# A change to a kernel

A Trainium2 kernel in raw Bass. Each change is traced through the code before it is run; then its result is given, and at the end why.

## The inputs

From the reference program:

~~~python
D_MODEL = 1024
BATCH = 1
SEQ = 512
DEPTH = 1
DEC_BATCH = 8
DEC_SEQ = 8
PAST_LEN = 2048
PAGE_SIZE = 128
HEAD_DIM = 64
D_ATTN = D_MODEL // 2
N_HEADS = D_ATTN // HEAD_DIM
N_KV_HEADS = N_HEADS // 4
GQA_GROUP = N_HEADS // N_KV_HEADS
KV_DIM = N_KV_HEADS * HEAD_DIM
N_BRANCH = 3
CMP_LEN = 32
CMP_STRIDE = 16
CMP_HIDDEN = HEAD_DIM
SEL_BLOCK = 64
N_SEL = 16
WINDOW = 512
ROT_DIM = HEAD_DIM // 4
ROPE_THETA = 500000.0
D_CONV = D_MODEL - D_ATTN
CONV_W = 3
D_MIX = D_ATTN + D_CONV
D_FF = ((8 * D_MODEL + 3 * 256 - 1) // (3 * 256)) * 256
N_IN = D_ATTN + 2 * N_BRANCH * KV_DIM + N_BRANCH * N_HEADS + 3 * D_CONV
Q_BLOCK = 64
EPS = 1e-6
NEG_INF = -1e30
SEL_BONUS = 1e3
kernel_name = 'hymba_nsa_shortconv_adaln_step'
~~~

The reference program's inputs, by name, type and shape:

~~~text
x_prompt: float32 [1, 512, 1024]
x_sample: float32 [8, 8, 1024]
cache_k_cmp: float32 [1, 160, 128, 2, 64]
cache_v_cmp: float32 [1, 160, 128, 2, 64]
cache_k_slc: float32 [1, 160, 128, 2, 64]
cache_v_slc: float32 [1, 160, 128, 2, 64]
state_k_win: float32 [1, 8, 512, 2, 64]
state_v_win: float32 [1, 8, 512, 2, 64]
state_conv: float32 [1, 8, 2, 512]
page_table: int32 [8, 16]
c_prompt: float32 [1, 1024]
c_sample: float32 [8, 1024]
w_ada: float32 [1, 1024, 6144]
b_ada: float32 [1, 6144]
ln1_g: float32 [1, 1024]
w_in: float32 [1, 1024, 2840]
q_norm_g: float32 [1, 64]
k_norm_g: float32 [1, 3, 64]
pe_cmp: float32 [1, 32, 64]
w_ck1: float32 [1, 2048, 64]
w_ck2: float32 [1, 64, 64]
w_cv1: float32 [1, 2048, 64]
w_cv2: float32 [1, 64, 64]
w_conv: float32 [1, 3, 512]
attn_out_g: float32 [1, 512]
conv_out_g: float32 [1, 512]
w_o: float32 [1, 1024, 1024]
ln2_g: float32 [1, 1024]
w_gu: float32 [1, 1024, 5632]
w_down: float32 [1, 2816, 1024]
~~~

## The kernel

This version passes the check below. Parts that the changes do not touch are left out, as marked.

~~~python
from contextlib import ExitStack
import concourse.bass as bass
import numpy as np
from concourse import mybir
ALU = mybir.AluOpType
ACT = mybir.ActivationFunctionType
AX = mybir.AxisListType.X
F32 = mybir.dt.float32
F32R = mybir.dt.float32r
I32 = mybir.dt.int32
U32 = mybir.dt.uint32
D = 1024
SEQ, NB, NQ = 512, 8, 8
TS = NB * NQ
TOK = SEQ + TS
HALF = TOK // 2
HD, NH, NKV, G = 64, 8, 2, 4
# ... lines 18 to 23 left out
NFT = NF // 128
NC1 = 30
NSEL_FREE = 13
LIFT, TIE = 2.0 ** 64, 1e-30
EPS = 1e-6
NEG = -1e30
QS = HD ** -0.5
WR = 4
CR = 4
TM = [128, 128, 128, 128, TS]
WIDE = TOK + TS
DN_ORDER = (4, 0, 1, 2, 3)
DN_KC = ((0, 1, 2, 3, 4, 5), (4, 3, 2, 1, 0, 5))
KEPT = NFT + 6
TQ, TKC, TVC, TKS, TVS, TKW, TVW, TG, TEND = 0, 512, 640, 768, 896, 1024, 1152, 1280, 1304
# ... lines 39 to 45 stand in the diff
HEADS_AT_ONCE = (4, 2, 1, 1)
STEPS = [(t, br, tuple(range(i, i + HEADS_AT_ONCE[t]))) for t in range(4) for br in range(2) for i in range(0, G, HEADS_AT_ONCE[t])]
NST = len(STEPS)
FIRST = [[s for s in range(NST) if STEPS[s][0] == t][0] for t in range(4)] + [NST]
# ... lines 50 to 60 stand in the diff
CONV_SCALE, SAMPLE_OUT, SAMPLE_SQUARE, ADA_ROWS, MOD_TURN, MOD_COLS, GATES, ROOT = 8, 9, 13, 14, 17, 18, 17, 22
def constants():
    c = np.zeros((128, C_END), np.float32)
    p = np.arange(128)
    c[:, C_ID:C_ID + 128] = np.eye(128)
    inv = np.float32(500000.0) ** (-np.arange(8, dtype=np.float32) * np.float32(2.0) / np.float32(16))
    def cs(pos):
        ang = pos.astype(np.float32)[:, None] * inv[None, :]
        return np.concatenate([np.cos(ang), np.sin(ang)], 1)
    for t in range(5):
        c[:, C_ROPE + 16 * t:C_ROPE + 16 * t + 16] = cs(t * 128 + p if t < 4 else PAST + p % NQ)
    c[:, C_ROPEC:C_ROPEC + 16] = cs(p * 16 + 31)
    c[:, C_CAUS + 384:C_CAUS + 512] = np.where(p[None, :] <= p[:, None], 0, NEG)
# ... lines 74 to 80 left out
    for gp in range(4):
# ... lines 82 to 92 left out
def plan_banks():
    start, ring, wide, low_ring, extra = [], [], [], [], []
# ... lines 95 to 111 left out
    for n in range(3):
        for m in range(4):
            ring += [("cv", n, m, h) for h in range(2)]
            if n == 2:
                if m < 2:
                    ring += [("xt", 16 + m, i) for i in range(4)]
                if m in (1, 2):
                    ring.append(("pre", 15 + m))
                if m == 0:
                    ring += [("qT", g) for g in range(4)] + [("kct", 0)]
                if m == 1:
                    ring.append(("cS", 0))
                if m in (2, 3):
                    ring.append(("cmp", 14 + m))
                if m == 2:
                    ring.append(("cPT", 0))
                if m == 3:
                    ring.append(("imp", 0))
    ring += [("kct", 1), ("ulast",), ("kTn",)]
    pairs = len(ring)
    def turned(gp, c):
        return [("T", gp, c, b) for b in range(2)]
    ring += turned(0, 0) + [("yss", 0)] + turned(0, 1) + [("yss", 1)]
    wide += [("cO", 0)]
    for gp in range(4):
        more = gp < 3
        ring += [("S", gp, 0)] + turned(gp, 2) + [("S", gp, 1)]
        ring += [("cS", gp + 1)] * more
        ring += turned(gp, 3) + [("S", gp, 2)] + turned(gp, 4) + [("kct", 2)] * (gp == 0) + [("S", gp, 3)]
        ring += [("cPT", gp + 1)] * more
        ring += [("S", gp, 4), ("Sn", gp)]
# ... lines 143 to 154 stand in the diff
            low_ring += [("pcPT", CMP_TURN[s], hh) for hh in range(2)]
        if s in Q_TURN:
            low_ring.append(("qP", Q_TURN[s]))
        if LAG <= s < NST + LAG:
            low_ring += [("pPT", s - LAG, k) for k in range(2)]
        if s in CMP_SCORE:
            low_ring += [("pcS", CMP_SCORE[s], k) for k in range(2)]
        if s in OUT_SUM:
            low_ring.append(("ss", OUT_SUM[s]))
        if s == MOD_TURN:
            low_ring.append(("mod", 1))
    wide += [("pO", t) for t in range(4)]
    extra += [("ada", 2), ("ada", 1)]
    before = len(ring)
    ring += [("wo", 0, 0), ("wo", 0, 1), ("oT", 4), ("ss", 3)]
    ring += [("wo", 0, t) for t in range(2, 5)]
    for t in range(6):
        if t < 5:
            ring.append(("wo", 1, t))
        if t == 5:
            ring += [("gu", 0, x, 0) for x in range(2)]
        if t:
            ring += [("hT", t - 1, h) for h in range(2)]
    for i, h in GU_ORDER[1:]:
        ring += [("gu", i, x, h) for x in range(2)]
    ring += [("dn", n, t) for n in range(2) for t in DN_ORDER]
    at, used = {}, [0] * 8
    for keys, banks in ((start, (0, 1, 2, 3, 4, 5, 7)), ([("ada", 0)], (6,)), ([("cmp", 15)], (7,)),
                        ([("in", n, t) for n in range(3) for t in range(5)], range(8)),
                        (ring[:pairs], (0, 1, 2, 3, 4, 5)), (ring[pairs:before], (0, 1, 2, 3, 4)),
                        (low_ring, (0, 1, 2, 3, 4)), (extra, (5,)),
                        (ring[before:], (0, 1, 2, 3, 4, 5)), (wide, (6, 7))):
        for i, k in enumerate(keys):
# ... lines 188 to 200 left out
def decoder_kernel(nc, a, o):
    at = plan_banks()
    chunks = plan_weights()
    chunk_of = {k: i for i, (k, _) in enumerate(chunks)}
    with ExitStack() as ctx:
        place = {}
        def sb(name, cols, dt=F32, parts=128):
            place[name] = -(-nc.sbuf_base // 32) * 32
            return ctx.enter_context(nc.sbuf_tensor(name, [parts, cols], dt))
# ... lines 210 to 217 left out
        cst = sb("cst", C_END)
        hbuf = sb("hbuf", 8 * TOK)
        hT = hbuf[:, :].rearrange("p (k n) -> p k n", k=8)
        kTc = hbuf[:, 0:2048].rearrange("p (b s n) -> p b s n", b=2, s=2)
        pT = hbuf[:, 2048:4096].rearrange("p (s n) -> p s n", s=16)
        pTn = hbuf[0:TS, 4096:4352].rearrange("p (x n) -> p x n", x=2)
        ppT = [hbuf[:, c:c + 512].rearrange("p (k n) -> p k n", k=4) for c in (0, 512, 3072, 3584)]
        ppTc = hbuf[0:PNC, 1024:2048].rearrange("p (h n) -> p h n", h=8)
        proj = sb("proj", 5 * TEND)
        pj = proj[:, :].rearrange("p (t n) -> p t n", t=5)
        xs = proj[:, 0:5 * D].rearrange("p (t n) -> p t n", t=5)
        wring = sb("wring", WR * 2048)
        wch = wring[:, :].rearrange("p (r k n) -> p r k n", r=WR, k=4)
        arena = sb("arena", NFT * TOK)
# ... lines 232 to 235 left out
        late = arena[:, CR * 2048:NFT * TOK]
        hcT = late[:, 0:4 * TOK].rearrange("p (f n) -> p f n", f=4)
        ssb, wsb = late[:, 0:2112], late[:, 2112:2688]
        pTw = late[:, 2688:3200].rearrange("p (s n) -> p s n", s=4)
        x1t = late[:, 2688:3712].rearrange("p (s n) -> p s n", s=2)
        osm = late[0:TS, 0:1536].rearrange("p (h c n) -> p h c n", h=8, c=3)
        otmp, sqo = late[:, 1536:2048], late[:, 2048:2560]
        ulr = pj[TS:TS + 18, 4, 0:512]
        uvT = sb("uvT", 4 * TOK)
# ... lines 245 to 249 left out
        crow, scrow = hbuf[0:9, 2 * D:3 * D], hbuf[0:9, D:2 * D]
        ptf = hbuf[0:NB, 0:128]
        sgb = uvT[:, 0:2 * TOK].rearrange("p (s n) -> p s n", s=2)
        yt = uvT[:, 2 * TOK:2 * TOK + 1024].rearrange("p (s n) -> p s n", s=2)
        mem = sb("mem", 4 * TOK + 2048 + 7168)
        vTt = mem[:, 0:4 * TOK]
        vT = vTt.rearrange("p (f n) -> p f n", f=4)
        att = mem[:, 4 * TOK + 2048:]
        w1v = att[:, 0:2048].rearrange("p (x j r h) -> p x j r h", x=2, j=8, r=2)
        gbc = att[:, 5120:7168].rearrange("p (s n) -> p s n", s=2)
        rk1, yrs = att[:, 2048:2948], att[:, 4864:5440]
        kTn = att[:, 3584:3712].rearrange("p (x n) -> p x n", x=2)
        kcT = [att[:, c:c + 128] for c in (4096, 4224, 4352, 4480, 4608, 4736, 3712, 3840, 3968)]
        kcm = att[:, 4864:6016].rearrange("p (b n) -> p b n", b=9)
        vcm = att[:, 6016:7168].rearrange("p (b n) -> p b n", b=9)
        nrm_room = [(att[:, 4096:4608], att[:, 4608:4864]), (uvT[:, 2088:2216], uvT[:, 2216:2280])]
        xcmp = [z.rearrange("p (j k c) -> p j k c", j=8, k=2) for z in
                (uvT[:, 0:2048], vTt[:, 0:2048], uvT[:, 0:512], uvT[:, 512:1024])]
        arows = sb("arows", 1536)
# ... lines 269 to 277 stand in the diff
        cT = sb("cT", 256)
        stT = sb("stT", 64)
        modt = sb("modt", 288)
        mod = modt[:, :].rearrange("p (l x k b) -> p l x k b", l=2, x=2, k=8)
        gains = sb("gains", 256)
        ulast = sb("ulast", 72)
        gat = sb("gat", 120)
        gate = gat[:, :].rearrange("p (t h c) -> p t h c", t=5, h=8)
# ... lines 286 to 292 stand in the diff
        half = slv[:, 0:2 * NC].rearrange("p (k n) -> p k n", k=2)
        slu = slv[:, 256:256 + 2 * NC].rearrange("p (k n) -> p k n", k=2)
        orows = uvT[:, 0:4 * 192]
        orow = orows[:, :].rearrange("p (g c n) -> p g c n", g=4, c=3)
        pti = sb("pti", 16, I32, parts=NB)[:, :]
        idx = sb("idx", 8, U32)
        idh = sb("idh", 16, U32)
        pebt = sb("pebt", 2, parts=64)
        pct = sb("pct", 8 * PNC)
        pcp = pct[:, :].rearrange("p (h n) -> p h n", h=8)
        epst = sb("epst", 1)
        ident = cst[:, C_ID:C_ID + 128]
        ws = pairs_at("ws", mem, 0, 8192)[:, :].rearrange("p (s x n) -> p s x n", s=2, x=2)
        hhi = pairs_at("hhi", hbuf, 0, 8 * TOK)[:, :].rearrange("p (k n) -> p k n", k=8)
        ws1 = [[pairs_at(f"ws1_{i}_{x}", z, c0, 2048)[:, :] for x, (z, c0) in enumerate(places)]
               for i, places in enumerate((((arena, 4096), (arena, 6144)), ((mem, 4 * TOK + 4096), (arena, 0))))]
        h1hi = [z[:, WIDE * k:WIDE * k + WIDE] for n, z in
                [(n, pairs_at(f"h1hi_{i}", z, c0, n * WIDE)) for i, (n, z, c0) in enumerate(
# ... lines 311 to 317 left out
        dn_hi = [pairs_at(f"dn_hi{i}", z, c0, 4 * WIDE)[:, :].rearrange("p (k n) -> p k n", k=4)
                 for i, (z, c0) in enumerate(((hbuf, 0), (cst, C_ROPE)))]
        dn_lo = [[(k0, n, pairs_at(f"dn_lo{i}_{k0}", z, c0, n * SEQ)[:, :].rearrange("p (k n) -> p k n", k=n))
                  for k0, n, z, c0 in places]
                 for i, places in enumerate((((0, 4, hbuf, 4 * WIDE),), ((0, 2, mem, 8192), (2, 2, proj, 5 * D))))]
        first_hi = [pairs_at(f"first_hi{k}", z, c0, WIDE)[:, :].rearrange("p (k n) -> p k n", k=1)
                    for k, (z, c0) in enumerate(((arows, 0), (uvT, 2 * TOK)))] + [dn_hi[0][:, k:k + 1] for k in (2, 3)]
        first_lo = [pairs_at(f"first_lo{k}", z, c0, SEQ)[:, :].rearrange("p (k n) -> p k n", k=1)
                    for k, (z, c0) in enumerate(((arows, WIDE), (selb, 0)))] + [dn_lo[0][0][2][:, k:k + 1] for k in (2, 3)]
        in_tail, dn_tail = selb[0:TS, :], sgb[0:TS, 0, 0:512]
        qP = [z[:, t] for z in [pairs_at(f"qP{i}", tile, c0, 2048)[:, :].rearrange("p (t y g n) -> p t y g n", t=2, y=2, g=4)
                                for i, (tile, c0) in enumerate(((mem, 4 * TOK + 2048), (arena, 0)))] for t in range(2)]
        kP = [pairs_at(f"kP{y}", tile, c0, 1024)[:, :].rearrange("p (x n) -> p x n", x=2)
              for y, (tile, c0) in enumerate(((mem, 4 * TOK + 2048 + 2560), (arena, 4096)))]
        kcP = pairs_at("kcP", sb("kcP_room", 64), 0, 64)[:, :].rearrange("p (y n) -> p y n", y=2)
# ... lines 333 to 347 left out
        (cleared, scrow_ready, x_square, x_root, xn_ready, hT_ready, u_end_ready, y_ready, y_square, y_inv,
# ... lines 349 to 352 left out
         h1_hi, halves_ready, first_high, first_low, ada_read, kp_high, kp_low, qp_high, in_tail_ready, dn_tail_ready) = (sem(n) for n in (
# ... lines 354 to 357 left out
            "h1_hi halves_ready first_high first_low ada_read kp_high kp_low qp_high in_tail_ready dn_tail_ready").split())
        def ps(key):
            return bank[at[key][0]]
        def want_free(eng, key):
            b, n = at[key]
            if n:
                eng.wait_ge(bank_free[b], n)
        def want_filled(eng, key):
            b, n = at[key]
            eng.wait_ge(bank_filled[b], n + 1)
        def want_emptied(eng, key):
            b, n = at[key]
            eng.wait_ge(bank_free[b], n + 1)
        def fills(ins, key):
            ins.then_inc(bank_filled[at[key][0]], 1)
# ... lines 373 to 393 left out
        def high(copy, dst, src):
            return copy(dst, src)
# ... lines 396 to 453 left out
        def probs(s, k, j):
            w = 128 * (STEPS[s][0] + 1)
            return psb[(2 * s + k) % 8][:, w * j:w * j + w]
        def column(s, k, j):
            return 8 * (s % 4) + k * len(STEPS[s][2]) + j
        block = ctx.enter_context(nc.Block())
        @block.sync
        def _(sp):
# ... lines 462 to 464 left out
            def load(i):
# ... lines 466 to 506 left out
                if kind == "wo" and kh == 0:
                    for k in range(NKV):
# ... lines 509 to 584 left out
            for b in range(NB):
                sp.dma_start(late[NQ * b:NQ * b + NQ, 0:1536].rearrange("q (h n) -> q h n", h=8),
# ... lines 587 to 592 left out
            for n in range(2):
                for i, t in enumerate(DN_ORDER):
# ... lines 595 to 600 left out
        def _(pool):
# ... lines 602 to 620 left out
            for i, (name, b, last) in enumerate(caches):
                if i >= CR:
                    want_filled(pool, caches[i - CR][2])
                if i == 2:
                    hidden_load(0)
                    hidden_load(1)
                    for x, w in enumerate(("w_ck2", "w_cv2")):
# ... lines 628 to 667 left out
            for s in range(NST):
                t, br, gs = STEPS[s]
                pool.wait_ge(p_recip, s + 1)
                for k in range(NKV):
                    for j, g in enumerate(gs):
                        c, h, z = column(s, k, j), G * k + g, probs(s, k, j)
                        pool.tensor_scalar(z, z, pinv[:, c:c + 1], gate[:, t, h, 1 + br:2 + br], ALU.mult, ALU.mult).then_inc(p_scaled, 1)
                if s == GATES:
                    want_filled(pool, ("pS", GATES, 0))
# ... lines 677 to 691 left out
        def spread_chunks(copy, u, i, n):
            key = ("xt", u, i)
            for k in range(2):
                ins = copy(xcmp[u % 2 + (0 if u < 16 else 2)][64 * (i % 2):64 * (i % 2) + 64, 4 * (i // 2):4 * (i // 2) + 4, k, 0:n],
# ... lines 696 to 698 left out
        def _(act):
# ... lines 700 to 706 left out
            for name, n in (("ln1_g", 8), ("ln2_g", 8), ("attn_out_g", 4), ("conv_out_g", 4)):
                dst, src = rowb[r0:r0 + n, :], a[name].rearrange("l (k p) -> (l k) p", p=128)
                if name == "attn_out_g":
                    dst = dst.rearrange("g (k d) -> g k d", k=NKV)
                    src = a[name].rearrange("l (k g d) -> (l g) k d", k=NKV, g=G)
# ... lines 712 to 719 left out
            def spread(u):
                for i in (0, 2):
# ... lines 722 to 724 left out
                    spread_chunks(act.copy, u, i, CH if u < 16 else PCH)
            def second_chunks(u):
# ... lines 727 to 730 left out
                act.copy(half[:, :, 0:m], ps(("pre", u))[64:128, 0:2 * n].rearrange("p (k c) -> p k c", k=2)[:, :, 1:n]
# ... lines 732 to 738 left out
            def first_hidden(k):
                act.wait_ge(h1_mod, min(k + 1, 4))
                high(act.copy, h1hi[k][:, 0:TOK], hT[:, k]).then_inc(h1_hi, 1)
            def high_job1(j):
                if j >= 2:
                    job1_read(act, j - 2)
                for key, raw, hi, lo in job1_parts(j):
                    weights(act, key)
                    ins = high(act.copy, hi, raw)
# ... lines 748 to 753 left out
            def sample_tail(n):
# ... lines 755 to 758 left out
                act.copy(in_tail[:, 0:w], ps(("in", n, 4))[TS:2 * TS, 0:w]).then_inc(in_tail_ready, 1)
            spread(0)
            for u in range(16):
                if u < 15:
                    spread(u + 1)
                if 2 <= u <= 6:
# ... lines 765 to 768 left out
                    act.activation(hbuf[0:TM[t], 0:D], xs[0:TM[t], t, :], ACT.Square, accum_out=small[0:TM[t], t:t + 1]
# ... lines 770 to 780 left out
                for t in X_AT.get(u, ()):
                    want_filled(act, ("xT", t, 1))
                    frees(act.copy(hT[:, 4:8, 128 * t:128 * t + TM[t]],
# ... lines 784 to 798 left out
            for n in (0, 2):
# ... lines 800 to 805 left out
                for t in range(4):
# ... lines 807 to 811 left out
                    frees(act.copy(dst, src), ("in", n, t))
# ... lines 813 to 815 left out
            for m in range(4):
                if m == 2:
                    high_job1(8)
                for h in range(2):
                    want_filled(act, ("cv", 0, m, h))
                    frees(act.copy(hcT[:, m, HALF * h:HALF * h + HALF], ps(("cv", 0, m, h))[:, 0:HALF]), ("cv", 0, m, h))
            for j in range(9, 12):
                high_job1(j)
            def turned_blocks(i):
                want_filled(act, ("kct", i))
                nb, m = (4, NC) if i < 2 else (1, PNC)
                for b in range(4 * i, 4 * i + nb):
                    c0 = 128 * (b - 4 * i)
                    ins = act.copy(kcT[b][:, 0:m], ps(("kct", i))[:, c0:c0 + m])
# ... lines 830 to 833 left out
            def cmp_turned(gp):
# ... lines 835 to 837 left out
                frees(act.copy(ctb, ps(("cPT", gp))[0:NC, 0:128]), ("cPT", gp))
            def cmp_rows(gp):
                want_filled(act, ("cO", gp))
                for i in range(4):
                    r = slice(32 * i, 32 * i + 32)
                    ins = act.copy(orow[r, gp, 0, :], ps(("cO", gp))[r, 64 * (i % 2):64 * (i % 2) + 64])
# ... lines 844 to 858 left out
                    act.activation(gat[0:TS, 96:120], pj[0:TS, 4, TG:TEND], ACT.Exp, scale=-1.0).then_inc(gate_exp, 1)
                if m == 2:
                    second_chunks(17)
                    hidden(17)
                    cmp_turned(0)
            def key_part(gp, c):
                want_filled(act, ("T", gp, c, 0))
                if c >= 2:
                    want_filled(act, ("S", gp, c - 2))
                elif gp:
                    want_filled(act, ("S", gp - 1, c + 3))
                frees(act.copy(kTc[:, 0, c % 2, :], ps(("T", gp, c, 0))[:, :]), ("T", gp, c, 0))
# ... lines 871 to 876 stand in the diff
            frees(act.copy(ulr, ps(("ulast",))[0:18, :]), ("ulast",))
            for h in range(2):
                key_part(0, h)
                if h == 0:
                    nrm(2)
                want_filled(act, ("yss", h))
                frees(act.activation(yrs[:, HALF * h:HALF * h + HALF], ps(("yss", h))[:, 0:HALF], ACT.Sqrt,
                                     bias=epst[:, 0:1], scale=1.0 / 512), ("yss", h))
            for gp in range(4):
                more = gp < 3
                key_part(gp, 2)
                if more:
                    cmp_exp(gp + 1)
                key_part(gp, 3)
                key_part(gp, 4)
                if gp == 0:
                    turned_blocks(2)
                    want_emptied(act, ("kct", 2))
# ... lines 895 to 900 stand in the diff
                for i in (0, 2, 4):
                    want_filled(act, ("PT", gp, i))
                    dst = pTw if i == 4 else pT[:, 4 * i:4 * i + 4, :]
                    frees(act.copy(dst, ps(("PT", gp, i))[:, :].rearrange("p (s n) -> p s n", s=4)), ("PT", gp, i))
                if more:
# ... lines 906 to 918 stand in the diff
                act.activation(sqo, ps(("pO", t))[:, :], ACT.Square).then_inc(a_square, 1)
            for s in range(NST + LAG):
                if s < NST:
                    for k in range(NKV):
                        want_emptied(act, ("pS", s, k))
                        for j in range(len(STEPS[s][2])):
                            z, c = probs(s, k, j), column(s, k, j)
                            act.activation(z, z, ACT.Exp, bias=pmin[:, c:c + 1], scale=-1.0, accum_out=psum[:, c:c + 1]).then_inc(p_soft, 1)
                if s in CMP_TURN:
                    t = CMP_TURN[s]
                    for hh in range(2):
                        want_filled(act, ("pcPT", t, hh))
                        frees(act.copy(ppTc[:, 4 * hh:4 * hh + 4, :],
                                       ps(("pcPT", t, hh))[0:PNC, :].rearrange("p (h n) -> p h n", h=4)), ("pcPT", t, hh))
                if s in Q_TURN:
                    queries_high(Q_TURN[s])
                if s in OUT_COPY:
                    t = OUT_COPY[s]
                    want_filled(act, ("ss", t))
                    frees(act.copy(ssr[:, 128 * t:128 * t + 128], ps(("ss", t))[:, 0:128]), ("ss", t))
                if s >= LAG:
                    v = s - LAG
                    n = len(STEPS[v][2]) * (STEPS[v][0] + 1)
                    for k in range(NKV):
                        key = ("pPT", v, k)
                        want_filled(act, key)
                        frees(act.copy(ppT[(2 * v + k) % 4][:, 0:n, :], ps(key)[:, 0:128 * n].rearrange("p (k n) -> p k n", n=128)), key)
                if s in CMP_EXP:
                    cmp_prob(CMP_EXP[s])
# ... lines 948 to 959 left out
            def second_half(t):
# ... lines 961 to 967 left out
                for k0, n, z, _ in hlo_at[1:]:
                    ins = high(act.copy, hhi[:, k0:k0 + n, cols], z[:, :, cols])
                ins.then_inc(h_high, 1)
            def high_job(j):
# ... lines 972 to 974 left out
                for key, (raw, hi, lo) in zip(keys, job_parts(j)):
                    weights(act, key)
                    ins = high(act.copy, hi, raw)
# ... lines 978 to 980 left out
                elif j > NFT and j != KEPT:
# ... lines 982 to 987 left out
                    for raw, hi, lo in job_acts(j):
                        ins = high(act.copy, hi[:, :, 0:TOK], raw)
                    ins.then_inc(hi_ready, 1)
            def first_acts(k0, k1):
                for k in range(k0, k1):
# ... lines 993 to 995 left out
                    high(act.copy, hi[:, :, 0:TOK], raw).then_inc(first_high, 1)
            for t in range(6):
                if t < 5:
# ... lines 999 to 1001 left out
                    act.activation(late[0:TM[t], 0:D], xs[0:TM[t], t, :], ACT.Square, accum_out=small[0:TM[t], 16 + t:17 + t]
# ... lines 1003 to 1025 left out
            def down_tail(n):
# ... lines 1027 to 1029 left out
                act.copy(dn_tail, ps(("dn", n, 4))[TS:2 * TS, :]).then_inc(dn_tail_ready, 1)
# ... lines 1031 to 1037 left out
        def _(dve):
# ... lines 1039 to 1293 left out
            def cmp_select(gp):
                link(dve.tensor_reduce(sel32[:, 1:31], rk1.rearrange("p (j i) -> p j i", j=NC1), AX, ALU.add))
                link(dve.tensor_scalar(sel32[:, 1:31], sel32[:, 1:31], NSEL_FREE - 0.5, NEG, ALU.is_gt, ALU.mult))
                link(dve.tensor_copy(selb[:, 128 * gp:128 * gp + 128].rearrange("p (j c) -> p j c", j=32),
# ... lines 1298 to 1363 left out
            def scores(gp, c):
                key = ("S", gp, c)
                if c < 4:
                    m = selb[:, 128 * gp:128 * gp + 128].unsqueeze(1).to_broadcast([128, 4, 128])
# ... lines 1368 to 1372 left out
            def cmp_shifted(t):
                if t:
                    want_filled(dve, ("pcPT", t - 1, 1))
                mb = cst[:, C_CMB + PNC * t:C_CMB + PNC * (t + 1)].unsqueeze(1).to_broadcast([128, 4, PNC])
                for k in range(NKV):
                    key = ("pcS", t, k)
                    want_filled(dve, key)
                    frees(dve.tensor_tensor(pcp[:, 4 * k:4 * k + 4, :],
                                            ps(key)[:, 0:128].rearrange("p (h n) -> p h n", h=4)[:, :, 0:PNC], mb, ALU.add), key)
                    want_emptied(dve, key)
                link(dve.tensor_reduce(small[:, 160:168], pcp, AX, ALU.max))
                dve.tensor_tensor(pcp, pcp, small[:, 160:168].unsqueeze(2).to_broadcast([128, 8, PNC]), ALU.subtract
                                  ).then_inc(p_in, 1)
            def cmp_normed(t):
                dve.wait_ge(p_exp, t + 1)
                m01 = cst[:, C_CM01 + PNC * t:C_CM01 + PNC * (t + 1)].unsqueeze(1).to_broadcast([128, 8, PNC])
                link(dve.tensor_tensor(pcp, pcp, m01, ALU.mult))
                link(dve.tensor_reduce(small[:, 160:168], pcp, AX, ALU.add))
                link(dve.tensor_scalar(small[:, 160:168], small[:, 160:168], 1e-30, None, ALU.max))
                link(dve.reciprocal(small[:, 160:168], small[:, 160:168]))
                link(dve.tensor_tensor(small[:, 160:168], small[:, 160:168], gate[:, t, :, 0], ALU.mult))
                dve.tensor_tensor(pcp, pcp, small[:, 160:168].unsqueeze(2).to_broadcast([128, 8, PNC]), ALU.mult
                                  ).then_inc(p_prob, 1)
            def keys_low():
                dve.wait_ge(kp_high, 1)
                low(dve, kcP[:, 1, 0:PNC], kcT[8][:, 0:PNC], kcP[:, 0, 0:PNC]).then_inc(kp_low, 1)
                for x in range(2):
                    dve.wait_ge(kp_high, x + 2)
                    frees(low(dve, kP[1][:, x], ps(("kP", x))[:, :], kP[0][:, x]), ("kP", x))
            def queries_low(t):
                dve.wait_ge(qp_high, t + 1)
                frees(low(dve, qP[t][:, 1], ps(("qP", t))[:, :].rearrange("p (g n) -> p g n", g=4), qP[t][:, 0]), ("qP", t))
            def sample_heads(gp, x):
                key = ("O", gp, x)
                want_filled(dve, key)
                for i in range(4):
                    r = slice(32 * i, 32 * i + 32)
                    ins = dve.tensor_scalar(orow[r, gp, 1 + x, :], ps(key)[r, 64 * (i % 2):64 * (i % 2) + 64],
                                            small[r, 116 + x:117 + x], None, ALU.mult)
                frees(ins, key)
                if x:
                    want_emptied(dve, ("cO", gp))
                    want_emptied(dve, ("O", gp, 1))
                    dve.tensor_copy(small[:, 251:252], orow[:, gp, 2, 0:1]).then_inc(o_row, 1)
# ... lines 1417 to 1420 left out
            for gp in range(4):
                more = gp < 3
# ... lines 1423 to 1430 left out
                if more:
                    cmp_scores(gp + 1)
                key_part(gp, 3)
                if gp:
                    sample_heads(gp - 1, 0)
                scores(gp, 2)
                key_part(gp, 4)
                if more:
                    cmp_probs(gp + 1)
                if gp:
                    sample_heads(gp - 1, 1)
                scores(gp, 3)
                scores(gp, 4)
                nm = cst[:, C_NEW + 64 * gp:C_NEW + 64 * gp + 64]
                masked(("Sn", gp), ssb[:, 2048:2112], ps(("Sn", gp))[:, 0:64], nm, 4)
                frees(masked(("Sn", gp), wsb[:, 512:576], ps(("Sn", gp))[:, 64:128], nm, 6), ("Sn", gp))
# ... lines 1447 to 1453 stand in the diff
                    cmp_groups(gp + 1)
                    cmp_importance(gp + 1)
                    cmp_rank(gp + 1)
                for i in (1, 3, 5):
                    key = ("PT", gp, i)
                    if i == 5:
                        evac(key, pTn, ps(key)[0:TS, 0:256].rearrange("p (x n) -> p x n", x=2))
                    else:
                        evac(key, pT[:, 4 * i:4 * i + 4, :], ps(key)[:, :].rearrange("p (s n) -> p s n", s=4))
                    if i == 1 and more:
                        cmp_select(gp + 1)
# ... lines 1465 to 1479 stand in the diff
                dve.reciprocal(pinv[:, c], psum[:, c]).then_inc(p_recip, 1)
            def out_raw(t):
                key = ("pO", t)
                dve.wait_ge(a_square, t + 1)
                frees(dve.tensor_tensor(oT[:, :, 128 * t:128 * t + 128], ps(key)[:, :].rearrange("p (g n) -> p g n", g=G),
                                        colT[:, 16:20].unsqueeze(2).to_broadcast([128, G, 128]), ALU.mult), key)
            def sample_out():
                dve.wait_ge(rows_back, 128)
                ov = pj[0:TS, 4, 0:512].rearrange("p (h d) -> p h d", h=8)
                ot = otmp[0:TS, :].rearrange("p (h d) -> p h d", h=8)
                for x in range(3):
                    cf = gate[0:TS, 4, :, x:x + 1].to_broadcast([TS, 8, 64])
# ... lines 1492 to 1495 left out
                        dve.tensor_tensor(ov, ov, ot, ALU.add).then_inc(attn_ready, 1)
            for s in range(NST + 1):
                if s < NST:
                    t, _, gs = STEPS[s]
                    w = 128 * (t + 1)
                    for k in range(NKV):
                        key = ("pS", s, k)
                        want_filled(dve, key)
                        if s >= 4:
                            want_filled(dve, ("pPT", s - 4, k))
                        for j in range(len(gs)):
                            c = column(s, k, j)
# ... lines 1508 to 1515 stand in the diff
                    cmp_shifted(CMP_EXP[s])
                if s in CMP_NORM:
                    cmp_normed(CMP_NORM[s])
                if s == CONV_SCALE:
                    scale_conv()
                if s == SAMPLE_OUT:
                    sample_out()
                if s == ADA_ROWS:
                    ada_rows(1)
                if s == MOD_COLS:
                    mod_cols(1)
                if s in OUT_SUM:
# ... lines 1528 to 1531 left out
            dve.tensor_scalar(otmp[0:TS, :].rearrange("p (g k d) -> p g k d", g=G, k=NKV),
                              pj[0:TS, 4, 0:512].rearrange("p (k g d) -> p g k d", g=G, k=NKV), small[0:TS, 20:21], None, ALU.mult
# ... lines 1534 to 1555 left out
            def first_half(t):
# ... lines 1557 to 1563 left out
                link(high(dve.tensor_copy, hhi[:, 0:4, cols], z[:, :, cols]))
# ... lines 1565 to 1599 left out
            for h in range(2):
# ... lines 1601 to 1603 left out
                for k0, n, z, zl in dst:
# ... lines 1605 to 1615 left out
                    link(high(dve.tensor_copy, hhi[:, k0:k0 + n, SEQ:TOK], w))
# ... lines 1617 to 1655 left out
        def _(pe):
# ... lines 1657 to 1659 left out
            def products(dst, pairs, first, last):
                for k, ((sh, sl), (mh, ml)) in enumerate(pairs):
# ... lines 1662 to 1665 left out
            def products_tail(dst, pairs, first, last):
                for k, (s, (mh, ml)) in enumerate(pairs):
# ... lines 1668 to 1897 left out
            for x, c in enumerate((TKS, TKW)):
# ... lines 1899 to 1933 left out
                    want_free(pe, key)
                    pe.wait_ge(s_exp, 2 * gp + (1 if i < 4 else 2))
                    if i < 5:
                        src = wsb[:, 0:512] if i == 4 else ssb[:, 512 * i:512 * i + 512]
                        for s in range(4):
                            ins = turn(ps(key)[:, 128 * s:128 * s + 128], src[:, 128 * s:128 * s + 128])
                    else:
                        turn(ps(key)[0:TS, 0:128], ssb[:, 2048:2112])
                        ins = turn(ps(key)[0:TS, 128:256], wsb[:, 512:576])
                    fills(ins, key)
            def values(gp):
                for i in range(6):
# ... lines 1946 to 1952 stand in the diff
                        pe.wait_ge(win_loaded[1], 32 * (gp + 1))
                    if x:
                        vv = [wnd[:, 1, b, :].rearrange("p (s n) -> p s n", s=4) for b in range(2)]
                        pp, ns, vc = pTw, 4, TVW
                    else:
                        vv = [cache(pe, 18 + 4 * gp + b) for b in range(2)]
                        pp, ns, vc = pT, 16, TVS
                    for s in range(ns):
                        for b in range(2):
                            r = slice(64 * b, 64 * b + 64)
                            pe.matmul(ps(key)[r, 0:128], pp[:, s, r], vv[b][:, s, :], start=s == 0, stop=False)
                    for b in range(2):
# ... lines 1965 to 1969 left out
            def turn_prompt_keys():
                for x, c in enumerate((TKS, TKW)):
                    key = ("kP", x)
                    want_free(pe, key)
                    for t in range(4):
                        ins = turn(ps(key)[:, 128 * t:128 * t + 128], pj[:, t, c:c + 128])
                    fills(ins, key)
            def turn_prompt_queries(t):
                key = ("qP", t)
                want_free(pe, key)
                for g in range(G):
                    ins = turn(ps(key)[:, 128 * g:128 * g + 128], pj[:, t, 128 * g:128 * g + 128])
                fills(ins, key)
            def side_by_side(dst, t, g, keys):
                for y, (a_, b_) in enumerate(((0, 1), (1, 0), (0, 0))):
                    for k in range(NKV):
                        r = slice(64 * k, 64 * k + 64)
                        ins[k] = pe.matmul(dst[k], qP[t][r, a_, g, :], keys[b_][r], start=y == 0, stop=y == 2)
            ins = [None, None]
            def prompt_cmp_products(t):
                pe.wait_ge(kp_low, 1)
                want_emptied(pe, ("qP", t))
                for k in range(NKV):
                    want_free(pe, ("pcS", t, k))
                for g in range(G):
                    side_by_side([ps(("pcS", t, k))[:, 32 * g:32 * g + 32] for k in range(NKV)], t, g,
# ... lines 1996 to 2001 stand in the diff
                key = ("yss", h)
                want_free(pe, key)
                for m in range(4):
                    last = pe.matmul(ps(key)[:, 0:HALF], cst[:, C_ONE:C_ONE + 128], hcT[:, m, HALF * h:HALF * h + HALF],
                                     start=m == 0, stop=m == 3)
                fills(last, key)
            want_emptied(pe, ("kct", 1))
            want_emptied(pe, ("kTn",))
            for gp in range(4):
                more = gp < 3
                score(gp, 0)
                turn_keys(gp, 2)
                score(gp, 1)
                if more:
                    cmp_scores(gp + 1)
                turn_keys(gp, 3)
                score(gp, 2)
                turn_keys(gp, 4)
                if gp == 0:
                    turn_blocks(2)
                score(gp, 3)
                if more:
# ... lines 2024 to 2040 stand in the diff
                want_free(pe, key)
                pe.wait_ge(a_square, t + 1)
                for g in range(G):
# ... lines 2044 to 2062 stand in the diff
                    for hh in range(2):
                        key = ("pcPT", t, hh)
                        want_free(pe, key)
                        for j in range(4):
                            last = turn(ps(key)[0:PNC, 128 * j:128 * j + 128], pcp[:, 4 * hh + j, :])
                        fills(last, key)
                if s in CMP_VALUE:
                    t = CMP_VALUE[s]
                    key = ("pO", t)
                    want_free(pe, key)
                    for hh in range(2):
                        want_emptied(pe, ("pcPT", t, hh))
                    for g in range(G):
                        for k in range(NKV):
                            pe.matmul(ps(key)[64 * k:64 * k + 64, 128 * g:128 * g + 128], vcm[0:PNC, 8, 64 * k:64 * k + 64],
                                      ppTc[:, G * k + g, :], start=g == 0, stop=False)
                if s in Q_TURN:
                    turn_prompt_queries(Q_TURN[s])
                if LAG <= s < NST + LAG:
                    v = s - LAG
                    t, _, gs = STEPS[v]
                    for k in range(NKV):
                        key = ("pPT", v, k)
                        want_free(pe, key)
                        for j in range(len(gs)):
                            pe.wait_ge(p_scaled, SOFT[v] + len(gs) * k + j + 1)
# ... lines 2089 to 2092 left out
                if s > LAG:
                    v = s - LAG - 1
                    t, br, gs = STEPS[v]
                    for k in range(NKV):
                        want_emptied(pe, ("pPT", v, k))
                    for j, g in enumerate(gs):
                        for kk in range(t + 1):
                            for k in range(NKV):
                                c0 = (TVS, TVW)[br] + 64 * k
# ... lines 2102 to 2106 left out
                if s in CMP_SCORE:
                    prompt_cmp_products(CMP_SCORE[s])
                if s in OUT_SUM:
                    sum_squares(OUT_SUM[s])
                if s in ADA1_AT:
                    ada_step(1, ADA1_AT[s])
# ... lines 2113 to 2177 left out
            def down(n, t, j, ks, first, last):
# ... lines 2179 to 2181 left out
                if t == 4:
                    return products_tail(dst, [(acts[k][0][:, SEQ:WIDE], w[i]) for i, k in enumerate(ks)], first, last)
                return products(dst, [((acts[k][0][:, cols], acts[k][1][:, cols]), w[i]) for i, k in enumerate(ks)], first, last)
# ... lines 2185 to 2217 left out
_OUTS += [(f"p_{n}", (1, 1, SEQ, NKV, HD)) for n in ("k_cmp", "v_cmp", "k_slc", "v_slc", "k_win", "v_win")]
_OUTS += [("p_conv", (1, 1, 2, 512))]
_OUTS += [(f"s_{n}", (1, NB, NQ, NKV, HD)) for n in ("k_cmp", "v_cmp", "k_slc", "v_slc")]
_OUTS += [(f"s_{n}", (1, NB, SEQ, NKV, HD)) for n in ("k_win", "v_win")]
# ... lines 2222 to 2228 left out
    arrays, ins, outs = {}, {}, {}
# ... lines 2230 to 2233 left out
        ins[name] = nc.dram_tensor(f"in_{name}", x.shape, _mybir.dt.from_np(x.dtype), kind="ExternalInput").ap()
# ... lines 2235 to 2239 left out
~~~

## The check

Each version is built for the chip and then run in the instruction-level simulator with its race detector on. The run must end, and the outputs must be finite and agree with the reference within bounds. A version can fail by a data race, a semaphore race, a deadlock, NaN or inf, wrong values, a read of memory that it has not written, or a refusal by the build. The simulator fills memory that was never written with NaN and refuses most reads of bytes that still belong to an earlier tile. The race detector takes semaphore waits and drains, with what follows from them, as order. Queue order serves between TensorE's matmuls and transposes, except in the row-tile case below; on another engine it does not order a compute instruction's write after an earlier compute instruction's read, whatever the distance. It also counts as data races, when nothing orders them, two engines on one PSUM bank and 32-partition quadrant, reads included; two matmuls from different row tiles of one tiling mode into one bank and quadrant; and two Pool instructions in which different Q7 cores both read or both write the same 16 partitions, the cores being counted from each operand's start partition. A wait on an engine's compute instruction covers its earlier compute instructions. Most reads of SBUF or PSUM bytes last written under another tensor's name are refused, padding included.

## Change 1, to the kernel above

~~~diff
--- before.py
+++ after.py
@@ -39,7 +39,7 @@
 C_ID, C_P8, C_ROPE, C_ROPEC, C_CAUS, C_CMB, C_CM01, C_NEW, C_WIN, C_OVL, C_TRI, C_ONE, C_END = np.cumsum(
     [0, 128, 8, 80, 16, 512, 124, 124, 256, 512, 32, 900, 128]).tolist()
 ADA_AT = {4: 0, 5: 1, 6: 2, 7: 3, 8: 4, 9: 5, 10: 6, 11: 7}
-ADA1_AT = {1: 0, 3: 1, 5: 2, 6: 3, 8: 4, 9: 5, 11: 6, 13: 7}
+ADA1_AT = {2: 0, 3: 1, 5: 2, 6: 3, 8: 4, 9: 5, 11: 6, 13: 7}
 X_AT = {8: (0, 1), 9: (2, 3), 10: (4,)}
 GU_ORDER = [(0, 0), (1, 0), (0, 1), (1, 1)] + [(i, h) for i in range(2, NFT) for h in range(2)]
 ADA_COLS = [(0, 2048), (3 * D, 2048), (2 * D, 1024), (5 * D, 1024)]
@@ -50,11 +50,11 @@
 SOFT = [sum(NKV * len(x[2]) for x in STEPS[:s]) for s in range(NST + 1)]
 LAG = 3
 Q_TURN = {0: 1, 2: 2, 8: 3}
-CMP_SCORE = {1: 1, 4: 2, 10: 3}
-CMP_EXP = {2: 1, 5: 2, 11: 3}
-CMP_NORM = {3: 1, 6: 2, 12: 3}
-CMP_TURN = {1: 0, 4: 1, 7: 2, 14: 3}
-CMP_VALUE = {3: 0, 5: 1, 9: 2, 16: 3}
+CMP_SCORE = {2: 1, 4: 2, 10: 3}
+CMP_EXP = {3: 1, 5: 2, 11: 3}
+CMP_NORM = {4: 1, 6: 2, 12: 3}
+CMP_TURN = {2: 0, 5: 1, 7: 2, 14: 3}
+CMP_VALUE = {3: 0, 6: 1, 9: 2, 16: 3}
 OUT_SQUARE = {6: 0, 10: 1, 18: 2}
 OUT_SUM = {7: 0, 11: 1, 19: 2}
 OUT_COPY = {8: 0, 12: 1, 20: 2}
@@ -143,12 +143,15 @@
         if more:
             ring.append(("imp", gp + 1))
             wide.append(("cO", gp + 1))
+        else:
+            ring += [("kP", x) for x in range(2)] + [("qP", 0)] + [("pcS", 0, k) for k in range(2)]
         ring += [("PT", gp, i) for i in range(6)]
+        if not more:
+            ring += [("pS", 0, k) for k in range(2)] + [("qP", 1)] + [("pS", 1, k) for k in range(2)]
         if more:
             ring += turned(gp + 1, 0) + turned(gp + 1, 1)
         wide += [("O", gp, 0), ("O", gp, 1)]
-    low_ring += [("kP", x) for x in range(2)] + [("qP", 0)] + [("pcS", 0, k) for k in range(2)]
-    for s in range(NST + LAG + 1):
+    for s in range(2, NST + LAG + 1):
         if s < NST:
             low_ring += [("pS", s, k) for k in range(2)]
         if s in CMP_TURN:
@@ -269,9 +272,10 @@
         stc = arows[0:16, 512:1024]
         rowb = sb("rowb", 128, parts=52)
         winb = mem[:, 4 * TOK:4 * TOK + 2048]
+        selb = sb("selb", 512)
         wnd = winb.rearrange("p (x b n) -> p x b n", x=2, b=2)
-        psb = [late[:, 2688:3200], late[:, 3200:3712], hbuf[:, 2048:2560], hbuf[:, 2560:3072], hbuf[:, 4096:4608]]
-        psb += [winb[:, 512 * i:512 * i + 512] for i in range(3)]
+        psb = [winb[:, 0:512], winb[:, 512:1024], late[:, 3200:3712], selb[:, :], hbuf[:, 2048:2560], hbuf[:, 2560:3072],
+               hbuf[:, 4096:4608], winb[:, 1024:1536]]
         ssr = late[:, 3712:4224]
         w2 = sb("w2", 128, parts=64)
         colT = sb("colT", 52)
@@ -286,7 +290,6 @@
         small = sb("small", 256)
         psum, pinv, pmin = small[:, 128:160], small[:, 176:208], small[:, 208:240]
         hss, hrt = sb("hss", NORM_COL[-1]), sb("hrt", NORM_COL[-1])
-        selb = sb("selb", 512)
         sel32 = sb("sel32", 32)
         imps = sb("imps", NC1)
         slv = late[0:64, 2304:2816]
@@ -871,6 +874,13 @@
             def cmp_prob(t):
                 act.wait_ge(p_in, t + 1)
                 act.activation(pct[:, :], pct[:, :], ACT.Exp, scale=QS).then_inc(p_exp, 1)
+            def queries_high(t):
+                want_filled(act, ("qP", t))
+                high(act.copy, qP[t][:, 0], ps(("qP", t))[:, :].rearrange("p (g n) -> p g n", g=4)).then_inc(qp_high, 1)
+            def prompt_keys_high():
+                for x in range(2):
+                    want_filled(act, ("kP", x))
+                    high(act.copy, kP[0][:, x], ps(("kP", x))[:, :]).then_inc(kp_high, 1)
             cmp_rows(0)
             turned_blocks(1)
             want_filled(act, ("ulast",))
@@ -895,6 +905,9 @@
                     high(act.copy, kcP[:, 0, 0:PNC], kcT[8][:, 0:PNC]).then_inc(kp_high, 1)
                 if more:
                     cmp_turned(gp + 1)
+                else:
+                    prompt_keys_high()
+                    queries_high(0)
                 act.wait_ge(s_min, gp + 1)
                 act.activation(ssb, ssb, ACT.Exp, bias=small[:, 112:113], scale=-1.0, accum_out=small[:, 114:115]).then_inc(s_exp, 1)
                 act.activation(wsb, wsb, ACT.Exp, bias=small[:, 113:114], scale=-1.0, accum_out=small[:, 115:116]).then_inc(s_exp, 1)
@@ -906,13 +919,6 @@
                     key_part(gp + 1, 0)
                     key_part(gp + 1, 1)
                     cmp_rows(gp + 1)
-            def queries_high(t):
-                want_filled(act, ("qP", t))
-                high(act.copy, qP[t][:, 0], ps(("qP", t))[:, :].rearrange("p (g n) -> p g n", g=4)).then_inc(qp_high, 1)
-            for x in range(2):
-                want_filled(act, ("kP", x))
-                high(act.copy, kP[0][:, x], ps(("kP", x))[:, :]).then_inc(kp_high, 1)
-            queries_high(0)
             cmp_prob(0)
             def out_square(t):
                 want_filled(act, ("pO", t))
@@ -1447,7 +1453,10 @@
                 want_emptied(dve, ("Sn", gp))
                 dve.tensor_reduce(small[:, 112:113], small[:, 104:109], AX, ALU.min)
                 dve.tensor_reduce(small[:, 113:114], small[:, 109:111], AX, ALU.min).then_inc(s_min, 1)
-                if gp == 3:
+                if not more:
+                    keys_low()
+                    queries_low(0)
+                    cmp_shifted(0)
                     dve.wait_ge(bias_loaded, 64)
                     ada_rows(2)
                 if more:
@@ -1465,15 +1474,8 @@
                 if more:
                     key_part(gp + 1, 0)
                     key_part(gp + 1, 1)
-                else:
-                    keys_low()
-                    queries_low(0)
-                    cmp_shifted(0)
                 dve.wait_ge(s_exp, 2 * gp + 2)
                 link(dve.reciprocal(small[:, 116:118], small[:, 114:116]))
-            for x in range(2):
-                sample_heads(3, x)
-            cmp_normed(0)
             def inverse_sums(s):
                 dve.wait_ge(p_soft, SOFT[s + 1])
                 c = slice(column(s, 0, 0), column(s, 0, 0) + NKV * len(STEPS[s][2]))
@@ -1508,8 +1510,13 @@
                             ins = dve.tensor_tensor_reduce(probs(s, k, j), ps(key)[:, w * j:w * j + w], cst[:, C_CAUS + 512 - w:C_CAUS + 512],
                                                            -QS, 3e38, ALU.add, ALU.min, pmin[:, c:c + 1])
                         frees(ins, key)
+                if s == 0:
+                    cmp_normed(0)
                 if s:
                     inverse_sums(s - 1)
+                if s == 1:
+                    for x in range(2):
+                        sample_heads(3, x)
                 if s in Q_TURN:
                     queries_low(Q_TURN[s])
                 if s in CMP_EXP:
@@ -1946,7 +1953,7 @@
                     want_emptied(pe, ("PT", gp, i))
                 for x in range(2):
                     if gp == 3 and x:
-                        prompt_cmp_products(0)
+                        prompt_scores(1)
                     key = ("O", gp, x)
                     want_free(pe, key)
                     if x:
@@ -1996,6 +2003,19 @@
                                  [kcP[:, y, :] for y in range(2)])
                 for k in range(NKV):
                     fills(ins[k], ("pcS", t, k))
+            def prompt_scores(s):
+                t, br, gs = STEPS[s]
+                w = 128 * (t + 1)
+                want_emptied(pe, ("qP", t))
+                if t == 0:
+                    want_emptied(pe, ("kP", br))
+                for k in range(NKV):
+                    want_free(pe, ("pS", s, k))
+                for j, g in enumerate(gs):
+                    side_by_side([ps(("pS", s, k))[:, w * j:w * j + w] for k in range(NKV)], t, g,
+                                 [kP[y][:, br, 0:w] for y in range(2)])
+                for k in range(NKV):
+                    fills(ins[k], ("pS", s, k))
             for h in range(2):
                 turn_keys(0, h)
                 pe.wait_ge(y_square, 4)
@@ -2024,17 +2044,22 @@
                     cmp_turn(gp + 1)
                 score(gp, 4)
                 score_new(gp)
+                if not more:
+                    turn_prompt_keys()
+                    turn_prompt_queries(0)
                 ada_step(2, 2 * gp)
                 if more:
                     cmp_values(gp + 1)
                 ada_step(2, 2 * gp + 1)
+                if not more:
+                    prompt_cmp_products(0)
                 turn_probs(gp)
                 if more:
                     turn_keys(gp + 1, 0)
                     turn_keys(gp + 1, 1)
                 else:
-                    turn_prompt_keys()
-                    turn_prompt_queries(0)
+                    prompt_scores(0)
+                    turn_prompt_queries(1)
                 values(gp)
             def sum_squares(t):
                 key = ("ss", t)
@@ -2044,19 +2069,9 @@
                     last = pe.matmul(ps(key)[:, 0:128], cst[:, C_ONE:C_ONE + 128], sqo[:, 128 * g:128 * g + 128],
                                      start=g == 0, stop=g == G - 1)
                 fills(last, key)
-            for s in range(NST + LAG + 1):
-                if s < NST:
-                    t, br, gs = STEPS[s]
-                    w = 128 * (t + 1)
-                    if t == 0:
-                        want_emptied(pe, ("kP", br))
-                    for k in range(NKV):
-                        want_free(pe, ("pS", s, k))
-                    for j, g in enumerate(gs):
-                        side_by_side([ps(("pS", s, k))[:, w * j:w * j + w] for k in range(NKV)], t, g,
-                                     [kP[y][:, br, 0:w] for y in range(2)])
-                    for k in range(NKV):
-                        fills(ins[k], ("pS", s, k))
+            for s in range(2, NST + LAG + 1):
+                if 2 <= s < NST:
+                    prompt_scores(s)
                 if s in CMP_TURN:
                     t = CMP_TURN[s]
                     pe.wait_ge(p_prob, t + 1)
~~~

### Trace

**Step 1, the hunks.**
- Tables: `ADA1_AT` moves its first key from 1 to 2. `CMP_SCORE`, `CMP_EXP`, `CMP_NORM`, `CMP_TURN` and `CMP_VALUE` shift for t = 0 to 2.
- `plan_banks`: kP, qP 0, pcS 0, pS 0, qP 1 and pS 1 join the gp 3 part of `ring`; `low_ring` starts at s = 2.
- Buffers: `selb` is allocated earlier; `psb` is reordered and includes `selb`.
- ACT: `prompt_keys_high` and `queries_high(0)` move ahead of the `s_min` wait of gp 3.
- DVE: `keys_low`, `queries_low(0)`, `cmp_shifted(0)` move after the `s_min` increment; `cmp_normed(0)` goes to s = 0, `sample_heads(3, x)` to s = 1.
- PE: new `prompt_scores`; steps 0 and 1 run inside gp 3; the loop starts at 2.

**Step 2, do PE fills follow the ring in gp 3?** The ring has Sn, kP0, kP1, qP0, pcS00, pcS01, PT0..5, pS00, pS01, qP1, pS10, pS11. PE issues `turn_prompt_keys`, `turn_prompt_queries(0)`, `prompt_cmp_products(0)`, `turn_probs`, `prompt_scores(0)`, `turn_prompt_queries(1)`, then `prompt_scores(1)` in `values(3)`. The orders are equal.

**Step 3, can gp 3 block?** With five banks, kP0 takes the bank of T(3,4,0), kP1 of T(3,4,1), qP0 of S3, pcS00 of S4, pcS01 of Sn; all are emptied before ACT or DVE waits on the new keys. DVE increments `s_min` before `keys_low`, so ACT's exponentials can proceed. `cmp_shifted(0)` needs pcS 0, which PE fills before it waits for `s_exp`. PT0..4 reuse kP0, kP1, qP0, pcS00, pcS01, all released there. pS00, pS01, qP1, pS10, pS11 reuse PT1..PT5. No cycle among the printed waits.

**Step 4, do the new `psb` rooms collide?** Step 0 writes `winb[:, 0:1024]`, the K windows. PE's reads of them precede the `pS` 0 fill that DVE waits for. Step 1 writes `late[:, 3200:3712]` and `selb`. DVE's last mask reads of `selb` are in `scores(3, c)`, followed by `want_emptied(dve, ("Sn", gp))`, whose increment covers earlier DVE instructions. Step 2 writes `hbuf[:, 2048:3072]` over `pT`; its `want_filled` is on a matmul issued after `values(3)`. Step 3 writes `hbuf[:, 4096:4608]` and the V window `winb[:, 1024:1536]`, likewise after `values(3)`. Names stay the same, and `selb` keeps 512 columns.

**Step 5, does `kP[0]` overwrite live ranks?** It begins at `att` column 2560, inside `rk1` (2048 to 2948). DVE's last read of `rk1` is `cmp_select(3)` in gp 2, before its `key_part(3, ...)`. Key parts for chunks 0 and 1 of gp 3 must reach PE before its scores; the exact wait in `score` is left out, so this rests on that helper. The slot mapping of `cache` under `kP[1]` is also left out; the new PE position skips only `turn_probs` and `ada_step`, which read no printed cache tile.

**Step 6, steps 0 to 3 of the prompt loop.** DVE at s = 0 empties pS 0, then `cmp_normed(0)` waits `p_exp` 1, supplied by ACT's `cmp_prob(0)` before its loop. At s = 1 it empties pS 1, then O(3,0) and O(3,1), before PE needs pO 0 at s = 3. `queries_high(1)` and `queries_low(1)` stay at s = 0, and PE fills qP 1 earlier.

**Step 7, number the new `low_ring`,** five banks taken in turn (the assignment line itself is left out; the printed tuple is `(0, 1, 2, 3, 4)`).
- s = 2: pS20 0, pS21 1, pcPT00 2, pcPT01 3, qP2 4, pcS10 5, pcS11 6.
- s = 3: pS30 7, pS31 8, pPT00 9, pPT01 10.
- s = 4: pS40 11, pS41 12, pPT10 13, pPT11 14, pcS20 15, pcS21 16.
- s = 5: pS50 17, pS51 18, pcPT10 19, pcPT11 20.

Entries 15 and 20 share bank 0: ("pcS", 2, 0) is immediately followed there by ("pcPT", 1, 1).

**Step 8, who empties pcS20?** Only `cmp_shifted(2)`, called by DVE at s = 5 through `CMP_EXP`. Its first action is `if t: want_filled(dve, ("pcPT", t - 1, 1))`, thus pcPT11. Only afterwards does it reach `frees(dve.tensor_tensor(pcp...), key)` for pcS20.

PE at s = 5 runs `CMP_TURN[5] = 1`: for hh = 1, `want_free(pe, key)` comes before the turns and `fills`. With n the count of all earlier uses of bank 0, it includes pcS20. PE waits for DVE to empty pcS20, and DVE waits for PE to fill pcPT11. Neither increment can come first.

**Step 9, could the distance be miscounted?** Between entries 15 and 20 lie pcS21, pS50, pS51 and pcPT10: `Q_TURN` has no 4 or 5, `OUT_SUM` starts at 7, `MOD_TURN` is 17, and pPT of s = 5 comes after pcPT. The distance is five whatever bank the list starts on. Before the change, `CMP_TURN` had t = 1 at s = 4, and in the same step its pcPT entries came before pcS 2; PE then filled pcPT11 before touching pcS20, so the wait was satisfied.

**Step 10, do the other t values share the cycle?** For t = 1, pcPT01 (3) precedes pcS10 (5). For t = 3, `CMP_TURN` has t = 2 at 7, before `CMP_SCORE` at 10. Only t = 2 is inverted. Both engines reach it: DVE's s = 4 waits for `pPT` 0 and `p_exp` 2 are met by ACT at s = 3, and PE's `p_prob` 2 comes from `cmp_normed(1)` at s = 4.

**Step 11, weighing.** The new rooms close through the printed waits, apart from hidden helper lines. The PE and DVE cycle at s = 5 is independent of timing, given round-robin banks. The forecast is a deadlock at ("pcPT", 1, 1) against ("pcS", 2, 0).

Verdict before the run: it deadlocks (chance of passing: 4 in 100).

### Result

The version deadlocked.

~~~text
DeadlockException: Deadlock detected!
simulate(): machine quiescent with 37 timeline(s) still parked — deadlock:
  core 0 I-1332: parked on SemWait { wait: SyncWait { sync_type: semaphore, id: 100, ant_name: Some("bank_filled0"), wait_mode: sem_ge_imm, wait_value: Some(53), wait_reg: None }, receive_overhead_ns: 8 }
  core 0 I-237: parked on SemWait { wait: SyncWait { sync_type: semaphore, id: 212, ant_name: Some("ada_read"), wait_mode: sem_ge_imm, wait_value: Some(17), wait_reg: None }, receive_overhead_ns: 0 }
  core 0 I-3155: parked on SemWait { wait: SyncWait { sync_type: semaphore, id: 100, ant_name: Some("bank_filled0"), wait_mode: sem_ge_imm, wait_value: Some(53), wait_reg: None }, receive_overhead_ns: 11 }
[cut]
~~~

## Trying a fix

Step 8 found it: PE's turn at s = 5 against DVE's `cmp_shifted(2)`. Two waits for `bank_filled0` at 53 fit DVE and ACT both wanting ("pcPT", 1, 1); the message names no engines and is cut. Entry `5: 1` must precede score 2.

~~~diff
--- before.py
+++ after.py
@@ -54,5 +54,5 @@
 CMP_EXP = {3: 1, 5: 2, 11: 3}
 CMP_NORM = {4: 1, 6: 2, 12: 3}
-CMP_TURN = {2: 0, 5: 1, 7: 2, 14: 3}
+CMP_TURN = {2: 0, 4: 1, 7: 2, 14: 3}
 CMP_VALUE = {3: 0, 6: 1, 9: 2, 16: 3}
 OUT_SQUARE = {6: 0, 10: 1, 18: 2}
~~~

At s = 4 the pcPT 1 entries precede pcS 2 in `low_ring` and on PE. The turn then waits for `p_prob` 2, which DVE gives at s = 4 from scores and exponentials of steps 2 and 3, without needing pcS 2. `ppTc` was last read at s = 3, and `CMP_VALUE` 1 at s = 6 still follows. The count of entries from s = 6 on is unchanged. The remaining risk is a hazard in the moved rooms that the early stop hid. Chance of passing: 85 in 100.

The patched version passed the check.

The run confirms that the one entry ends the deadlock and that the moved work passes; it was not run on a chip. The patch cures the fault. It gives up that entry's shift: the turn of t = 1 is back at s = 4, the step in which `cmp_normed(1)` gives `p_prob` 2, one step less of slack for PE. Moving `CMP_SCORE` of t = 2 to s = 5 is another place: pcPT comes first there.

## Why change 1 failed

The deciding rule is the code's own bank waits: a bank's next key is filled only after the key before it is emptied, so that emptying may not wait for the later fill. Before the change the old entry `4: 1` in `CMP_TURN` protected these lines. A chip would hang too (not run): the Trainium skill's page on debugging hangs names unsatisfiable semaphore waits as a cause of hangs.

The trace in hindsight. The forecast was right, and for the real cause: steps 7 to 9 decided it.

Step 1 is false in "shift for t = 0 to 2": only entries of t = 0 and 1 move, and no t = 2 entry changes, which is why the order inverted. Step 10 is false in "are met by ACT at s = 3": ACT supplies `p_exp` 2, but `pPT` 0 is filled by PE at s = 3.

Round-robin assignment, the wait in `score` and the `cache` slots rested on left-out lines. The deadlock fits the first. The patched version keeps the moved work and rooms of steps 3 to 6, so no second fault shows there in the simulator.

To carry over. When a table moves a fill to another step, renumber the bank ring and check, for each key whose place or neighbour in a bank changes, that emptying the key before it does not wait, directly or through other engines, for that key's fill.
